# A change to a kernel

A Trainium2 kernel in raw Bass. Each change is traced through the code before it is run; then its result is given, and at the end why.

## The inputs

From the reference program:

~~~python
D_MODEL = 1024
BATCH = 1
SEQ = 1024
DEPTH = 2
DEC_BATCH = 8
DEC_SEQ = 4
PAST_LEN = 1024
PAGE_SIZE = 128
HEAD_DIM = 128
N_MEM = 256
ML_HEADS = 4
ML_W = ML_HEADS * HEAD_DIM
ML_CHUNK = 128
GM_GROUPS = 4
GM_GW = 128
GM_W = GM_GROUPS * GM_GW
GM_CHUNK = 128
AT_HEADS = 8
AT_KV_HEADS = 2
AT_W = AT_HEADS * HEAD_DIM
KV_W = AT_KV_HEADS * HEAD_DIM
IDX_HEADS = 8
IDX_DIM = 64
TOPK_MAX = 256
Q_BLOCK = 128
XA_HEADS = 4
XA_W = XA_HEADS * HEAD_DIM
ROPE_THETA = 500000.0
ROPE_FRAC = 4
NORM_EPS = 1e-6
N_EVEN = (DEPTH + 1) // 2
N_ODD = DEPTH // 2
EVEN_SPLITS = (ML_W, ML_W, ML_W, ML_W, ML_HEADS, ML_HEADS, ML_W,
               GM_W, GM_W, GM_W,
               XA_W, XA_W)
ODD_SPLITS = (AT_W, KV_W, KV_W, AT_W,
              IDX_HEADS * IDX_DIM, IDX_HEADS, IDX_DIM,
              XA_W, XA_W)
EVEN_IN = sum(EVEN_SPLITS)
ODD_IN = sum(ODD_SPLITS)
EVEN_OUT = ML_W + GM_W + XA_W
ODD_OUT = AT_W + XA_W
kernel_name = 'hybrid_mlstm_gmlp_dsa_decoder_step'
~~~

The reference program's inputs, by name, type and shape:

~~~text
x_prompt: float32 [1, 1024, 1024]
x_sample: float32 [8, 4, 1024]
state_mlstm_C: float32 [1, 8, 4, 128, 128]
state_mlstm_n: float32 [1, 8, 4, 128]
state_mlstm_m: float32 [1, 8, 4]
cache_attn_k: float32 [1, 80, 128, 2, 128]
cache_attn_v: float32 [1, 80, 128, 2, 128]
cache_idx_k: float32 [1, 80, 128, 64]
cache_mem_k: float32 [2, 8, 256, 4, 128]
cache_mem_v: float32 [2, 8, 256, 4, 128]
page_table: int32 [8, 8]
mem_prompt: float32 [1, 256, 1024]
norm_even: float32 [1, 1024]
w_in_even: float32 [1, 1024, 5128]
b_if_even: float32 [1, 8]
mlstm_hnorm: float32 [1, 512]
gmlp_ln_g: float32 [1, 512]
gmlp_ln_b: float32 [1, 512]
gmlp_w: float32 [1, 4, 128, 128]
gmlp_b: float32 [1, 4, 128]
w_out_even: float32 [1, 1536, 1024]
norm_odd: float32 [1, 1024]
w_in_odd: float32 [1, 1024, 4168]
attn_qn: float32 [1, 128]
attn_kn: float32 [1, 128]
w_out_odd: float32 [1, 1536, 1024]
w_mem_kv: float32 [2, 1024, 1024]
mem_qn: float32 [2, 128]
mem_kn: float32 [2, 128]
~~~

## The kernel

This version passes the check below. Parts that the changes do not touch are left out, as marked.

~~~python
import concourse.bass as bass
from concourse import mybir
from contextlib import ExitStack
import numpy as np
F32 = mybir.dt.float32
F32R = mybir.dt.float32r
ALU = mybir.AluOpType
ACT = mybir.ActivationFunctionType
AX = mybir.AxisListType
P = 128
D = 1024
KC = D // P
SEQ = 1024
NB, NT = 8, 4
# ... lines 15 to 37 left out
class Stage:
# ... lines 39 to 48 left out
    def sem(self, name, n=None):
# ... lines 50 to 52 left out
        self.nums.append(sem.num)
# ... lines 54 to 60 left out
    def clear(self):
        runs = []
        for n in sorted(self.nums):
            if runs and runs[-1][1] == n:
                runs[-1][1] = n + 1
            else:
                runs.append([n, n + 1])
        for lo, hi in runs:
            self.nc.all_engine_barrier(sems_to_clear=range(lo, hi))
    def block(self, last=False):
        self.ctx.callback(self.clear_range if last else self.clear)
# ... lines 72 to 84 left out
def products(pe, out, terms):
    last = len(terms) - 1
    for k, ((xh, xl), (wh, wl)) in enumerate(terms):
        pe.matmul(out, xh, wh, start=(k == 0), stop=False)
        pe.matmul(out, xh, wl, start=False, stop=False)
        ins = pe.matmul(out, xl, wh, start=False, stop=(k == last))
# ... lines 91 to 99 left out
    link(G.affine_select(out=t, in_=t, compare_op=op, fill=fill, base=base, pattern=pattern, channel_multiplier=mult))
# ... lines 101 to 146 left out
    at = 3584 + CW * (q - EARLY_SLICES[0])
# ... lines 148 to 369 left out
def follow(plan, units, dense, amid={}, **streams):
# ... lines 371 to 389 left out
def front0_plan():
    plan = [[] for _ in range(92)]
    plan[0] = ["norm"] * 3
    for s in range(1, 8):
        plan[s].append("norm")
    for s in range(1, 19):
        plan[s].append("keys")
    for s in range(10, 13):
        plan[s].append("gates")
    for s in range(19, 37):
        plan[s].append("mem")
    for s in range(20, 26):
        plan[s].append("rows")
    plan[36].append("turn")
    for s in range(37, 53):
        plan[s].append("cached")
    for s in range(53, 62):
        plan[s].append("state")
    for s in range(61, 79):
        plan[s].append("chunk")
    for s in range(79, 92):
        plan[s].append("mlp")
    return plan
def layer0_front(nc, c, a, o):
# ... lines 414 to 424 left out
    plan = front0_plan()
    with Stage(nc, "layer0") as s:
# ... lines 427 to 432 left out
        S, X = s.sb("scratch", [P, 7232]), c.scratch
# ... lines 434 to 464 left out
        before, fade = s.sb("m_before", [NH, 16]), s.sb("fade", [NH, 16])
# ... lines 466 to 548 left out
        def smp(ap):
# ... lines 550 to 567 left out
        def _(sp):
# ... lines 569 to 617 left out
            def loads_rows():
# ... lines 619 to 636 left out
                sp.dma_start(o[7][0].rearrange("b h -> h b"), smp(m)[:, :, NT - 1]).then_inc(mst, 16)
# ... lines 638 to 794 left out
            def load_gu(i):
                t = tile_at(i)
                last = late_gate(i)
                if i >= 2 and not last:
# ... lines 799 to 801 left out
                sp.wait_ge(*stored_by(unit_of(E_U if last else E_GB, t)))
                sp.dma_start(u_of(i)[0:rows_in(t), :], c.h_even[cols_in(t), E_U:E_U + CW]).then_inc(gu_in[2 if last else i % 2], 16)
                if not last:
# ... lines 805 to 862 left out
        def _(pool):
# ... lines 864 to 879 left out
            made = Link(pool, c.made)
            def rstds():
                for n in range(RAW):
                    load_w(n)
                first_constants(G, c, made)
# ... lines 885 to 898 left out
            def keys():
                others = other_constants(G, c, made)
# ... lines 901 to 1007 left out
        def _(pe):
# ... lines 1009 to 1034 left out
            def norms():
                yield
                pe.wait_ge(c.made, 2)
# ... lines 1038 to 1046 left out
            def keys():
# ... lines 1048 to 1056 left out
                for p in range(16):
# ... lines 1058 to 1066 left out
                    if p == 3:
                        pe.wait_ge(c.made, CONSTANTS)
# ... lines 1069 to 1078 left out
            def gate_rows():
                pe.wait_ge(ifd, 1)
                N = TOK // 3
# ... lines 1082 to 1345 left out
        def _(act):
# ... lines 1347 to 1396 left out
            def keys():
# ... lines 1398 to 1402 left out
                for p in range(16):
                    l = p // 8
                    if p == 3:
                        act.wait_ge(c.made, CONSTANTS)
# ... lines 1407 to 1539 left out
        def _(dve):
# ... lines 1541 to 1621 left out
            def keys():
# ... lines 1623 to 1630 left out
                for p in range(16):
                    if p == 3:
                        dve.wait_ge(c.made, CONSTANTS)
# ... lines 1634 to 1645 left out
            def gate_rows():
                N = TOK // 3
# ... lines 1648 to 1651 left out
            def rows():
# ... lines 1653 to 1671 left out
                for j in range(NT):
                    mp = smp(m)[:, :, j - 1] if j else before[:, NB:2 * NB]
                    link(V.tensor_tensor(smp(m)[:, :, j], mp, smp(lf)[:, :, j], ALU.add))
                    link(V.tensor_tensor(smp(m)[:, :, j], smp(m)[:, :, j], smp(li)[:, :, j], ALU.max))
                    if j:
                        link(V.tensor_tensor(smp(b)[:, :, j], smp(b)[:, :, j - 1], smp(lf)[:, :, j], ALU.add))
                    else:
                        link(V.tensor_copy(smp(b)[:, :, 0], smp(lf)[:, :, 0]))
# ... lines 1680 to 1684 left out
                for lo, view, n in ((0, chunks, P), (NB, smp, NT)):
# ... lines 1686 to 1893 left out
            def weights(i):
# ... lines 1895 to 1911 left out
            def chunk():
# ... lines 1913 to 1917 left out
                weights(1)
                yield
                for i in range(1, T1):
# ... lines 1921 to 1931 left out
                    if i + 1 < T1:
                        weights(i + 1)
# ... lines 1934 to 1983 left out
def front_plan():
    UNITS = 8 * (TILES + 1)
    plan = [[] for _ in range(UNITS + 1)]
    plan[0] = ["norm"] * 3
    for s in range(1, 8):
        plan[s].append("norm")
    for s in range(2, 12):
        plan[s].append("prep")
    amid = {}
    for s in range(12, 16):
        amid[s] = ["smp"]
        plan[s].append("smp")
    plan[16].append("smp")
    plan[17].append("smp")
    for s in range(18, 27):
        amid[s] = ["index"]
        plan[s].append("index")
# ... lines 2001 to 2007 left out
    for s in range(62, 72):
        plan[s].append("find")
    for s in range(62, 73):
        plan[s].append("qk")
    return plan, amid
def layer1_front(nc, c, a, o):
# ... lines 2014 to 2031 left out
    plan, amid = front_plan()
    with Stage(nc, "front") as s:
# ... lines 2034 to 2038 left out
        S = c.scratch
# ... lines 2040 to 2059 left out
        smp = c.bias_smp[0:SMP, 0:N]
# ... lines 2061 to 2141 left out
        def _(sp):
# ... lines 2143 to 2245 left out
            def loads_qk():
# ... lines 2247 to 2260 left out
                sp.dma_start(c.bias_rows[:, :, :], bc(smp, 1, 8)).then_inc(b_out, 16)
# ... lines 2262 to 2283 left out
            follow(plan, UNITS, dense, amid, norm=loads_norm(), prep=stores_prep(), smp=loads_smp(), index=loads_first(), find=idle(),
# ... lines 2285 to 2293 left out
        def _(pool):
# ... lines 2295 to 2424 left out
            follow(plan, UNITS, dense, amid, norm=rstds(), prep=rotates(), smp=doubles(), index=blocks(), find=idle(), mem=squares_mem(),
                   cached=squares_cached(), qk=heads_ready(), copy=idle(), cached_copy=idle(), decide=idle())
        @block.tensor
        def _(pe):
# ... lines 2429 to 2656 left out
            follow_halves(plan, UNITS, half, amid, norm=norms(), prep=preps(), smp=smps(), index=pairs, find=idle(), mem=mems(), cached=cacheds(),
                          qk=first_heads(), copy=idle(), cached_copy=idle(), decide=idle())
        @block.scalar
        def _(act):
# ... lines 2661 to 2758 left out
            def finds():
# ... lines 2760 to 2779 left out
                above(len(BY_DVE), LAST, SMP, smp)
# ... lines 2781 to 2787 left out
                for n, v in enumerate([rows_at(i) for i in BY_DVE] + [smp] + [rows_at(i) for i in BY_ACT if i not in LATE_TIES]):
# ... lines 2789 to 2875 left out
            follow(plan, UNITS, dense, amid, norm=squares(), prep=copies(), smp=smps(), index=relus(), find=finds(), mem=mems(), cached=exps_of_cached(),
# ... lines 2877 to 2879 left out
        def _(dve):
# ... lines 2881 to 2977 left out
            def smps():
# ... lines 2979 to 3010 left out
                V.tensor_copy(smp[:, 0:PAST], psA[0:SMP, :]).then_inc(xsr2, 1)
                V.tensor_copy(smp[:, PAST:N], psB[0:SMP, 0:NT]).then_inc(xsr2, 1)
                dve.wait_ge(xsr2, 2)
                link(V.tensor_tensor(smp[:, PAST:N], smp[:, PAST:N], ok[:, :], ALU.mult))
                link(V.tensor_scalar(ok[:, :], ok[:, :], 1.0, -CUT, ALU.subtract, ALU.mult))
                link(V.tensor_tensor(smp[:, PAST:N], smp[:, PAST:N], ok[:, :], ALU.add))
                yield
            def adds():
                for i, hs in PARTS:
# ... lines 3020 to 3029 left out
                    if hs[-1] == IH - 1:
                        own = c.bias[:, bias_at(i + 1) - P:bias_at(i + 1)]
                        link(V.tensor_tensor(own, own, c.lid_qk[:, :], ALU.min))
# ... lines 3033 to 3082 left out
            def finds():
                mine = [(COL[i], P, rows_at(i), flags_at(i)) for i in BY_DVE] + [(LAST, SMP, smp, flags_smp)]
# ... lines 3085 to 3140 left out
                todo = [(COL[i], P, rows_at(i)) for i in BY_DVE] + [(LAST, SMP, smp)] + [(COL[i], P, rows_at(i)) for i in BY_ACT if i not in LATE_TIES]
# ... lines 3142 to 3181 left out
                yield
                for k in range(TILES + 1):
                    if k < TILES:
                        maxima(k)
                    yield
                    if k:
                        outs(k - 1)
                    if k + 1 < TILES:
                        sums(k + 1)
                    yield
            def copies_of_mems():
                for k in range(TILES + 1):
                    if k:
                        back(k - 1)
                    yield
                    yield
            def gated_rows():
                dve.wait_ge(vmix, NB)
                dve.wait_ge(g_in[0], 16 * 5)
                for g in range(NH):
                    e = slice(P * g, P * g + P)
                    ins = V.tensor_tensor(gx[0][0:SMP, e], psA[own_rows(g), 512:512 + P], gx[0][0:SMP, e], ALU.mult)
                ins.then_inc(yd, 1)
            def each_rstd():
                dve.wait_ge(rs, T1)
                for g in range(NH):
                    ins = V.tensor_copy(rows_rstd[own_rows(g), :], mss[0][0:SMP, g:g + 1])
                link(ins)
            def copies_of_cached():
                yield
                for b in range(NB):
                    dve.wait_ge(ktr, 2 * b + 2)
                    if b == 0:
                        dve.wait_ge(od, TILES)
                    V.tensor_scalar(ckT[:, :, P:2 * P], heads(psC[:, 512:1024]), qn[:, 0:1], None, ALU.mult).then_inc(kcd, 1)
                    yield
                while True:
                    yield
            def cacheds():
                sums(TILES)
                dve.wait_ge(qe, T1)
                dve.wait_ge(ystored[1], 16 * 4)
                dve.wait_ge(qt, TILES)
                for g in range(NH):
                    ins = V.tensor_tensor(qTm[:, g, :, :], bc(qTs[:, g, :], 1, NB), c.seq_cols[:, :, :], ALU.mult)
                ins.then_inc(masked, 1)
                dve.wait_ge(qn_in, 16)
                yield
                for b in range(NB):
                    if b == 1:
                        each_rstd()
                    yield
                maxima(TILES)
                dve.wait_ge(ex, T1)
                V.reciprocal(rows_tot[:, :], rows_tot[:, :]).then_inc(rcp, 1)
                dve.wait_ge(rcp, T1)
                V.tensor_scalar(pr[:, 0:MEM], pr[:, 0:MEM], rows_tot[:, :], None, ALU.mult).then_inc(pn, 1)
                yield
                dve.wait_ge(pt, T1)
                for j in range(MC):
                    V.tensor_tensor(pTm[j], bc(heads(psC[:, P * j:P * j + P]), 2, NB), bc(c.seq_cols[:, :, :], 1, NH), ALU.mult).then_inc(pm, 1)
                for _ in range(5):
                    yield
                gated_rows()
                yield
            follow(plan, UNITS, dense, amid, norm=norms(), prep=idle(), smp=smps(), index=adds(), find=finds(), mem=mems(), cached=cacheds(),
                   qk=idle(), copy=copies_of_mems(), cached_copy=copies_of_cached(), decide=decides())
            dve.wait_ge(nsd, NOW)
def bias_at(i):
    return P * i * (i + 1) // 2
def rotate(eng, link, x, half, table, tmp, rows, n):
    cos, sin = (bc(table[0:rows, j, :], 1, n) for j in range(2))
    x1, x2 = x[:, :, 0:half], x[:, :, half:2 * half]
    t = [tmp[0:rows, j] for j in range(4)]
    eng.tensor_tensor(t[0], x1, cos, ALU.mult)
    eng.tensor_tensor(t[1], x2, sin, ALU.mult)
    eng.tensor_tensor(t[2], x2, cos, ALU.mult)
    link(eng.tensor_tensor(t[3], x1, sin, ALU.mult))
    eng.tensor_tensor(x1, t[0], t[1], ALU.subtract)
    link(eng.tensor_tensor(x2, t[2], t[3], ALU.add))
# ... lines 3262 to 3277 stand in the diff
def layer1_back(nc, c, a, o):
    T1, L, B = TILES + 1, TILES, TILES
    SC = HD ** -0.5
    QK, H10, N = (QH + KVH) * HD, QH + KVH, PAST + NT
    JOBS, UNITS, KRING, TRING, RAW = QH * B, 16, 4, 6, 4
    HALVES = (slice(0, 512), slice(512, 1024))
    TILE, PREP = [L] + list(range(L)), [0, L] + list(range(1, L))
    at_prep = lambda t: PREP.index(t)
    rows_in = lambda t: P if t < TILES else SMP
    cols_in = lambda t: slice(P * t, P * t + rows_in(t))
    block_of = lambda g: g // QH
    width = lambda g: (block_of(g) + 1) * P
# ... lines 3290 to 3296 stand in the diff
    plan = back_plan()
    with Stage(nc, "back") as s:
        with Stage(nc, "back_first") as first:
            G = first.sb("smp", [P, 2 * OUT_CHUNKS * D])
            F = first.sb("scratch", [P, 7168])
        wh, wl = (s.sb(n, [P, OUT_CHUNKS, D], F32R) for n in ("w_hi", "w_lo"))
        yt = [s.sb(f"yT{u}", [P, 3072], F32R) for u in range(2)]
        s.sb("scratch_end", [P, 1024])
        X = c.scratch
        kT, v = s.sb("kT", [P, KVH, TOK]), s.sb("v", [P, T1, KVH * HD])
        rt = c.rope
        sm, pT, qT = ([F[:, 1024 * u:1024 * u + 1024] for u in us] for us in ((0, 1, 2), (3, 4), (5, 6)))
        gc = [c.keysT[1][:, :, :].rearrange("p h m -> p (h m)"), c.vals[1][:, :, :].rearrange("p m n -> p (m n)")]
        pT = [t.rearrange("p (k q) -> p k q", q=P) for t in pT]
        qT = [t.rearrange("p (h q) -> p h q", q=P) for t in qT]
        mx, neg, tot, rec = ([s.sb(f"{n}{u}", [P, w]) for u in range(r)] for n, w, r in (
            ("max", 2, 3), ("neg", 1, 3), ("total", 1, 4), ("rec", 1, 2)))
        minus = s.sb("minus_scale", [P, 1])
        sq = X[:, 2560:3840]
        qk, gam, tmp, ssq = c.qk, c.qk_gam, c.qk_tmp, c.qk_ssq
        WH, WL = G[:, 0:OUT_CHUNKS * D], G[:, OUT_CHUNKS * D:2 * OUT_CHUNKS * D]
        kp = [[c.key_page(r, p) if r < 2 else WH[:, 1024 * r + 256 * p:1024 * r + 256 * p + 256] for p in range(4)] for r in range(KRING)]
        skT = [(WH[:, 4096 + 1024 * u:5120 + 1024 * u] if u < 2 else WL[:, 2048 + 1024 * u:3072 + 1024 * u]).rearrange("p (n k) -> p n k", n=KVH)
               for u in range(TRING)]
        qz = WH[:, 6144:8192].rearrange("p (n b q) -> p n b q", n=KVH, b=NB)
        xr = WH[:, 8192:8192 + 2 * N].rearrange("p (r k) -> p r k", r=2)
        pn = WH[:, 10304:10368].rearrange("p (r k) -> p r k", r=2)
        pnT = WH[0:SMP, 10368:10624].rearrange("p (r q) -> p r q", r=2)
        vp = [of[:, at:at + 2048].rearrange("p (g n) -> p g n", g=PAGES) for of, at in (
            (WL, 0), (WL, 2048), (WH, 0), (WH, 2048), (WL, 4096), (WL, 6144), (WL, 0), (WL, 2048))]
        by_pool = lambda u: (2, 3) if u % 2 == 0 else (3,)
        spT = WL[:, 8192:10240].rearrange("p (r k q) -> p r k q", r=2, k=PAGES)
        gs = WL[0:4 * NT, 10240:12288].rearrange("p (n b d) -> p n b d", n=KVH, b=NB)
        eq, cum = WL[:, 8192:8960], WL[:, 8960:9728]
        ties, need = s.sb("ties", [P, 1]), s.sb("need", [P, 1])
        own = s.sb("own", [P, 2, NB])
        smx, sneg, stot = s.sb("smp_max", [P, 2, 3]), s.sb("smp_neg", [P, 2]), s.sb("smp_total", [P, 2])
        raw = c.raw
        yb, x = ([X[:, at + w * u:at + w + w * u] for u in range(2)] for at, w in ((0, 1536), (3072, D)))
        yh, yl = ([t[:, at:at + 1536].rearrange("p (k q) -> p k q", q=P) for t in yt] for at in (0, 1536))
        psS, psX = s.ps("s", 1024), s.ps("x", 1024)
        psT, psO = c.banks[:, 0:1024], c.banks[:, 1024:2048]
        bankO, bankQ, bankX, bankY, bankZ = psO[:, 0:512], psO[:, 512:1024], psX[:, 0:512], psX[:, 512:1024], psT[:, 512:1024]
        kq_in, vp_in, w_in = s.pool_sem("kp_by_pool_in", KRING), s.pool_sem("vp_by_pool_in", 3), s.pool_sem("w_in", RAW)
        qk_in, v_in, kst = s.sem("qk_in", 2), s.sem("v_in", 4), s.sem("k_stored", 2)
        squ, red, rq, qtr, qcp, dch, pch = (s.sem(n) for n in (
            "squares", "sums", "rotated", "q_transposed", "q_copied", "dve_chain", "pool_chain"))
        rsd, rq2 = s.sem("rstd"), s.sem("rotated_by_dve")
        chosen, biased = s.sem("late_ties_chosen"), s.sem("late_bias")
        made, vst, outs = s.sem("made"), s.sem("v_stored"), s.sem("outs")
        g_in, stored = s.sem("gate_in", 2), s.sem("y_stored", 2)
        ss, md, ng, ex, tr, te, od, rc, yd = (s.sem(n) for n in (
            "scores", "masked", "neg_max", "exps", "p_transposed", "pT_copied", "mixed", "reciprocal", "y"))
        b_in, gs_in = s.sem("bias_in"), s.sem("smp_gate_in")
        kp_in, vq_in, va_in = s.sem("kp_in", KRING), s.sem("vp_by_sp_in", 2), s.sem("vp_by_act_in", 2)
        ktr, kca, kcd, sc2, ye, nsc, sng, sex, pns, spt, spa, spd, pvd, sy, sst = (s.sem(n) for n in (
            "k_transposed", "kT_by_act", "kT_by_dve", "smp_scores", "smp_scores_read", "new_scores", "smp_neg_max", "smp_exps",
            "smp_p_normed", "smp_p_transposed", "smp_pT_by_act", "smp_pT_by_dve", "smp_mixed", "smp_y", "smp_y_stored"))
        wsd = s.sem("weights_split")
        y_in, x_in, ytr, yhi, ylo, mm, add, fin = (s.sem("y_in", 2), s.sem("x_in", 2), s.sem("y_transposed"), s.sem("upper"), s.sem("lower"),
                                                   s.sem("products"), s.sem("sums_added"), s.sem("out_stored", 2))
        block = s.block(last=True)
        def groups(g):
            n = block_of(g) + 1
            return [(k, min(4, n - k)) for k in range(0, n, 4)]
        first_group = [sum(len(groups(j)) for j in range(g)) for g in range(JOBS + 1)]
        def by_token(rows, at, n, t):
            at += 4 * HD * n
            return rows[SEQ:TOK, at:at + 4 * HD].rearrange("(b t) d -> t b d", b=NB)[t].rearrange("b (g d) -> g b d", g=4)
        def wait_rotated(eng, p):
            if p == 2:
                eng.wait_ge(rq2, 1)
            else:
                eng.wait_ge(rq, p - 2)
        def value_page(eng, b, p):
            page = eng.value_load(c.page_ids[0:1, PAGES * b + p:PAGES * b + p + 1], min_val=0, max_val=a["cache_attn_v"].shape[1] - 1)
            return a["cache_attn_v"][0, bass.ds(page, 1)].rearrange("o s h d -> (o s) (h d)")
        def x_rows(t):
            return c.x1[cols_in(t), :]
        def out_rows(t):
            return o[1].rearrange("b t d -> (b t) d") if t == L else o[0][0, cols_in(t), :]
        @block.sync
        def _(sp):
            n_pool = a["cache_attn_k"].shape[1]
            def load_qk(p):
                t, u = PREP[p], p % 2
                if p >= 4:
                    sp.wait_ge(qtr, 3 * (p - 3))
                    sp.wait_ge(kst[u], 16 * (p // 2 - 1))
                sp.dma_start(qk[u][0:rows_in(t), :], c.h_odd[cols_in(t), 0:QK]).then_inc(qk_in[u], 16)
                load_value(p)
            def load_value(p):
                t, u = PREP[p], p % 2
                sp.dma_start(v[0:rows_in(t), t, :], c.h_odd[cols_in(t), O_KV + KVH * HD:O_KV + 2 * KVH * HD]).then_inc(v_in[p % 4], 16)
            def store_kv(p):
                t, u = PREP[p], p % 2
                wait_rotated(sp, p)
                sp.dma_start(o[9][0, 0, cols_in(t)].rearrange("t h d -> t (h d)"), qk[u][0:rows_in(t), QH * HD:QK]).then_inc(kst[u], 16)
                store_value(p)
            def store_value(p):
                t, u = PREP[p], p % 2
                vo = o[10][0, 0, cols_in(t)].rearrange("t h d -> t (h d)") if t < TILES else o[13][0].rearrange("b t h d -> (b t) (h d)")
                sp.wait_ge(v_in[p % 4], 16 * (p // 4 + 1))
                sp.dma_start(vo, v[0:rows_in(t), t, :]).then_inc(vst, 16)
            def load_k(u):
                r, (gr, hf, _) = u % KRING, unit(u)
                if u >= KRING:
                    sp.wait_ge(ktr, 2 * (u - KRING + 1))
                for p in range(4 - len(by_pool(u))):
                    at = PAGES * seq_of(u) + 4 * hf + p
                    page = sp.value_load(c.page_ids[0:1, at:at + 1], min_val=0, max_val=n_pool - 1)
# ... lines 3408 to 3415 stand in the diff
                load_k(3)
                load_qk(3)
                for r in range(2):
                    sp.dma_start(xr[:, r, :], c.bias_rows[4 * NT * r:4 * NT * r + 4 * NT].rearrange("q m k -> (q m) k")).then_inc(b_in, 16)
                store_value(0)
                store_value(1)
                for todo in STEPS:
                    for p, step in todo:
                        if step == TURN[p]:
                            store_kv(p)
                        if step == TURN[p] + 2 and p + 2 < T1:
                            load_qk(p + 2)
                    yield
            def smps():
                def load_v(b, pages):
                    for p in pages:
                        sp.dma_start(vp[b][:, p, :], value_page(sp, b, p)).then_inc(vq_in[b // 2 - 1 if b < 7 else 0], 16)
                for u in range(UNITS + 7):
                    if u + KRING < UNITS:
                        load_k(u + KRING)
                    if 12 <= u < 14:
                        n = u - 12
                        for t in range(NT):
                            sp.dma_start(gs[4 * t:4 * t + 4, n], by_token(c.h_odd, O_GC, n, t)).then_inc(gs_in, 16)
                    if u == UNITS:
                        sp.wait_ge(ktr, 2 * UNITS)
                    if UNITS <= u < UNITS + 2:
                        load_v(3, range(4 * (u - UNITS), 4 * (u - UNITS) + 4))
                    if u == UNITS + 2:
                        sp.wait_ge(sc2, 4)
                    if UNITS + 2 <= u < UNITS + 4:
                        load_v(5, range(4 * (u - UNITS - 2), 4 * (u - UNITS - 2) + 4))
                    yield
                for w in range(2 * NB):
                    if w == 4:
                        sp.wait_ge(pvd, 1)
                        sp.wait_ge(vq_in[0], 16 * PAGES)
                        load_v(7, range(PAGES))
                    yield
            def jobs():
                for g in range(JOBS + 3):
                    i, h = divmod(g, QH)
                    if h == 2 and i:
                        sp.wait_ge(yd, QH * i)
                        sp.dma_start(c.y_odd[cols_in(i - 1), 0:QH * HD], gc[(i - 1) % 2]).then_inc(stored[(i - 1) % 2], 16)
                    if h == 3 and i + 1 < B:
                        if i:
                            sp.wait_ge(stored[(i + 1) % 2], 16 * ((i + 1) // 2))
                        sp.dma_start(gc[(i + 1) % 2], c.h_odd[cols_in(i + 1), O_GC:O_GC + QH * HD]).then_inc(g_in[(i + 1) % 2], 16)
                    yield
            def weights():
                yield
                yield
                sp.wait_ge(sy, 4)
                for n in range(KVH):
                    for t in range(NT):
                        sp.dma_start(by_token(c.y_odd, 0, n, t), gs[4 * t:4 * t + 4, n]).then_inc(sst, 16)
                for _ in range(17):
                    yield
                for j in range(2):
                    load_y(j)
                    load_x(j)
                while True:
                    yield
            def load_y(j):
                t, u = TILE[j], j % 2
                if j == 0:
                    sp.wait_ge(sst, 16 * 2 * 4)
                    sp.wait_ge(qtr, 3 * (T1 - 2))
                    sp.wait_ge(kst[0], 16 * 4)
                    sp.wait_ge(kst[1], 16 * 3)
                else:
                    sp.wait_ge(stored[t % 2], 16 * (t // 2 + 1))
                    if j >= 2:
                        sp.wait_ge(ytr, 3 * (j - 1))
                sp.dma_start(yb[u][0:rows_in(t), :], c.y_odd[cols_in(t), :]).then_inc(y_in[u], 16)
            def load_x(j):
                t, u = TILE[j], j % 2
                if j >= 2:
                    sp.wait_ge(fin[u], 16 * (j // 2))
                sp.dma_start(x[u][0:rows_in(t), :], x_rows(t)).then_inc(x_in[u], 16)
            def store_out(j):
                t, u = TILE[j], j % 2
                if j == T1 - 1:
                    for n, e in enumerate(HALVES):
                        sp.wait_ge(add, j + n + 1)
                        sp.dma_start(out_rows(t)[:, e], x[u][:, e]).then_inc(fin[u], 16)
                    return
                sp.wait_ge(add, j + 1)
                sp.dma_start(out_rows(t), x[u][0:rows_in(t), :]).then_inc(fin[u], 16)
            def outputs():
                yield
                yield
                for j in range(T1):
                    if j + 2 < T1:
                        load_y(j + 2)
                    store_out(j)
                    if j + 2 < T1:
                        load_x(j + 2)
                    yield
            follow(plan, 0, None, prep=preps(), smp=smps(), job=jobs(), ties=idle(), weights=weights(), out=outputs())
            sp.wait_ge(fin[0], 16 * 6)
            sp.wait_ge(fin[1], 16 * 4)
            sp.wait_ge(vst, 16 * T1)
        @block.gpsimd
        def _(pool):
            G = nc.gpsimd
            link = Link(pool, pch)
            n_pool = a["cache_attn_v"].shape[1]
            def preps():
                G.memset(minus[:, :], -SC).then_inc(made, 1)
                load_last_k(2)
                load_last_k(3)
# ... lines 3529 to 3540 stand in the diff
                        y = heads(qk[u][0:rows, :], H10)
                        at = step - 1
                        if at == 0:
                            pool.wait_ge(red, p - 1)
# ... lines 3545 to 3550 stand in the diff
                            continue
                        if at == 1:
                            for lo, hi, j, n in ((0, QH * HD, 0, QH), (QH * HD, QK, 1, KVH)):
                                part = heads(qk[u][0:rows, lo:hi], n)
                                link(G.tensor_tensor(part, part, bc(gam[0:rows, j, :], 1, n), ALU.mult))
                        if at == 2:
# ... lines 3557 to 3562 stand in the diff
                    pool.wait_ge(ktr, 2 * (u - KRING + 1))
                for p in by_pool(u):
                    at = PAGES * seq_of(u) + 4 * hf + p
                    page = pool.value_load(c.page_ids[0:1, at:at + 1], min_val=0, max_val=n_pool - 1)
                    src = a["cache_attn_k"][0, bass.ds(page, 1)].rearrange("o s h d -> (o s) (h d)")
                    pool.dma_start(kp[r][p], src).then_inc(kq_in[r], 16)
            def load_v(b, pages):
                for p in pages:
                    pool.dma_start(vp[b][:, p, :], value_page(pool, b, p)).then_inc(vp_in[b // 2 - 1], 16)
            def smps():
                for u in range(UNITS + 7):
                    if u + KRING < UNITS:
                        load_last_k(u + KRING)
                    if 12 <= u < 16:
                        load_v(2, range(2 * (u - 12), 2 * (u - 12) + 2))
                    if u == UNITS:
                        pool.wait_ge(sc2, 4)
                    if UNITS <= u < UNITS + 4:
                        load_v(4, range(2 * (u - UNITS), 2 * (u - UNITS) + 2))
                    yield
                for w in range(2 * NB):
                    if w == 4:
                        pool.wait_ge(pvd, 1)
                        load_v(6, range(PAGES))
                    yield
            def weights():
                pool.wait_ge(ktr, 2 * (UNITS - 2))
                for w in range(RAW):
                    load_slice(w)
                yield
                yield
                for w in range(2 * OUT_CHUNKS):
                    if w + RAW < 2 * OUT_CHUNKS:
                        load_slice(w + RAW)
                    yield
            def load_slice(w):
                if w >= RAW:
                    pool.wait_ge(wsd, w - RAW + 1)
                k, half = divmod(w, 2)
                pool.dma_start(raw[w % RAW], a["w_out_odd"][:, k, 512 * half:512 * half + 512]).then_inc(w_in[w % RAW], 16)
            follow(plan, 0, None, prep=preps(), smp=smps(), job=idle(), ties=idle(), weights=weights(), out=idle())
        @block.tensor
        def _(pe):
            T = nc.tensor
            def preps():
                for todo in STEPS:
                    for p, step in todo:
                        rows, u, j = rows_in(PREP[p]), p % 2, step - TURN[p]
                        if j < 0:
                            continue
                        wait_rotated(pe, p)
                        pe.wait_ge(qcp, 3 * p + j)
                        for h in range(4 if j < 2 else KVH):
                            at = P * (4 * j + h)
                            ins = T.transpose(bankQ[:, rows * h:rows * h + rows], qk[u][0:rows, at:at + P], c.ident[0:rows, 0:rows])
                        ins.then_inc(qtr, 1)
                    yield
            def turned(u):
                r = u % KRING
                if u >= 2:
                    loads = u // KRING + (r >= 2)
                    pe.wait_ge(kp_in[r], 16 * (4 - len(by_pool(u))) * loads)
                    pe.wait_ge(kq_in[r], 16 * len(by_pool(u)) * loads)
                else:
                    pe.wait_ge(qcp, 3)
                for n, (bank, copied) in enumerate(((bankX, kca), (bankZ, kcd))):
                    pe.wait_ge(copied, u)
                    for p in range(4):
                        ins = T.transpose(bank[:, P * p:P * p + P], kp[r][p][:, HD * n:HD * n + HD], c.ident[:, :])
                    ins.then_inc(ktr, 1)
            def smp_scores(m):
                pe.wait_ge(kca, 4 * m + 4)
                pe.wait_ge(kcd, 4 * m + 4)
                if m == 0:
                    pe.wait_ge(qcp, 6)
                pe.wait_ge(ye, m)
                for n in range(KVH):
                    for q in range(4):
                        u, e = 4 * m + q, slice(32 * q, 32 * q + 32)
                        ins = T.matmul(bankY[e, :], qz[:, n, seq_of(u), e], skT[u % TRING][:, n, :], start=(n == 0), stop=(n == 1),
# ... lines 3643 to 3793 left out
            follow(plan, 0, None, prep=preps(), smp=smps(), job=jobs(), ties=idle(), weights=idle(), out=outputs())
        @block.scalar
        def _(act):
# ... lines 3797 to 3803 left out
            def preps():
# ... lines 3805 to 3810 left out
                act.wait_ge(made, 2)
# ... lines 3812 to 3818 left out
                for todo in STEPS[2:]:
                    for p, step in todo:
# ... lines 3821 to 3824 left out
                        j = step - TURN[p]
# ... lines 3826 to 3902 left out
            follow(plan, 0, None, prep=preps(), smp=smps(), job=jobs(), ties=late_biases(), weights=idle(), out=outputs())
        @block.vector
        def _(dve):
# ... lines 3906 to 3929 left out
            def smps():
# ... lines 3931 to 3952 left out
                dve.wait_ge(made, 11)
                link(V.reciprocal(stot[:, :], stot[:, :]))
                for gr in range(2):
                    V.tensor_scalar(xr[:, gr, :], xr[:, gr, :], stot[:, gr:gr + 1], None, ALU.mult).then_inc(pns, 1)
                    dve.wait_ge(pns, 2 * gr + 1)
                    V.tensor_tensor(pn[:, gr, :].rearrange("p (b j) -> p b j", j=NT), bc(xr[:, gr, PAST:N], 1, NB), bc(own[:, gr, :], 2, NT), ALU.mult)\
# ... lines 3959 to 4001 left out
            def jobs():
                dve.wait_ge(made, 1)
# ... lines 4004 to 4025 left out
            def weights():
# ... lines 4027 to 4062 left out
            follow(plan, 0, None, prep=preps(), smp=smps(), job=jobs(), ties=late_ties(), weights=weights(), out=outputs())
# ... lines 4064 to 4069 left out
def decoder(nc, a, o, stop=99):
    c = Names()
    with Stage(nc, "all") as st, nc.allow_non_contiguous_dma(reason="columns of a few hundred elements"):
# ... lines 4073 to 4083 left out
        c.one = st.sb("one", [P, 1])
# ... lines 4085 to 4097 left out
        S, H = c.scratch, QH + KVH
# ... lines 4099 to 4107 left out
        with Stage(nc, "even") as E:
# ... lines 4109 to 4112 left out
            c.made = st.sem("made")
# ... lines 4114 to 4166 left out
~~~

## The check

Each version is built for the chip and then run in the instruction-level simulator with its race detector on. The run must end, and the outputs must be finite and agree with the reference within bounds. A version can fail by a data race, a semaphore race, a deadlock, NaN or inf, wrong values, a read of memory that it has not written, or a refusal by the build. The simulator fills memory that was never written with NaN and refuses most reads of bytes that still belong to an earlier tile.

## Change 1, to the kernel above

~~~diff
--- before.py
+++ after.py
@@ -3262,16 +3262,15 @@
 LATE_TIES = (5, 4)
 def back_plan():
     plan = [[] for _ in range(77)]
-    for s in range(1, 40):
-        plan[s].append("smp")
-    for s in range(57):
-        plan[s].append("prep")
-    for g in range(67):
-        plan[g].append("job")
-    for s in (3, 5, 7, 9, 10, 11, 13, 15, 17, 18):
+    for s in range(67):
+        order = ("smp", "job", "prep") if 2 <= s < 5 else ("prep", "job", "smp") if 18 <= s < 21 else ("smp", "prep", "job")
+        last = {"smp": 40, "prep": 57, "job": 67}
+        plan[s] += [what for what in order if s < last[what] and (s or what != "smp")]
+    for s in (5, 6, 8, 9, 10, 11, 13, 14, 16, 18):
         plan[s].append("ties")
     for s in range(39, 65):
-        plan[s].append("weights")
+        if s != 48:
+            plan[s] += ["weights"] * (1 + (s == 51))
     for s in range(66, 77):
         plan[s].append("out")
     return plan
@@ -3290,7 +3289,7 @@
     halves = lambda g: [(k, min(512, width(g) - k)) for k in range(0, width(g), 512)]
     first_half = [sum(len(halves(j)) for j in range(g)) for g in range(JOBS + 1)]
     START = {p: max(1, 8 * p - 18) for p in range(2, T1)}
-    TURN = {p: 4 if p == 2 else 6 for p in START}
+    TURN = {p: 4 if p == 2 else 7 if p == 4 else 6 for p in START}
     STEPS = [[(p, s - START[p]) for p in range(2, T1) if 0 <= s - START[p] < TURN[p] + 3] for s in range(57)]
     unit = lambda u: (u // 8, u // 4 % 2, u % 4)
     seq_of = lambda u: 4 * (u // 8) + u % 4
@@ -3408,8 +3407,8 @@
                     src = a["cache_attn_k"][0, bass.ds(page, 1)].rearrange("o s h d -> (o s) (h d)")
                     sp.dma_start(kp[r][p], src).then_inc(kp_in[r], 16)
             def preps():
+                load_qk(2)
                 load_k(2)
-                load_qk(2)
                 load_value(0)
                 load_value(1)
                 sp.dma_start(gc[0], c.h_odd[cols_in(0), O_GC:O_GC + QH * HD]).then_inc(g_in[0], 16)
@@ -3529,12 +3528,6 @@
                 pool.wait_ge(made, 1)
                 G.memset(qz, 0.0).then_inc(made, 1)
                 pool.wait_ge(made, 2)
-                G.memset(own[:, :, :], 0.0).then_inc(made, 1)
-                for b in range(NB):
-                    q = b % 4
-                    pool.wait_ge(made, 3 + b)
-                    G.memset(own[32 * q:32 * q + 32, b // 4, b:b + 1], 1.0).then_inc(made, 1)
-                pool.wait_ge(made, 3 + NB)
                 for todo in STEPS:
                     for p, step in todo:
                         rows, u = rows_in(PREP[p]), p % 2
@@ -3545,6 +3538,7 @@
                             link(G.tensor_tensor(ssq[u][0:rows, :], ssq[u][0:rows, :], c.half[0:rows, 0:H10], ALU.pow))
                             if p == 2:
                                 pool.sem_inc(rsd, 1)
+                                mark_own()
                                 continue
                             link(G.tensor_tensor(y, y, bc(ssq[u][0:rows, :], 2, HD), ALU.mult))
                         if p == 2:
@@ -3557,6 +3551,13 @@
                             rotate(G, link, y, HD // 8, rt[:, PREP[p]], tmp, rows, H10)
                             pool.sem_inc(rq, 1)
                     yield
+            def mark_own():
+                G.memset(own[:, :, :], 0.0).then_inc(made, 1)
+                for b in range(NB):
+                    q = b % 4
+                    pool.wait_ge(made, 3 + b)
+                    G.memset(own[32 * q:32 * q + 32, b // 4, b:b + 1], 1.0).then_inc(made, 1)
+                pool.wait_ge(made, 3 + NB)
             def load_last_k(u):
                 r, (gr, hf, _) = u % KRING, unit(u)
                 if u >= KRING:
~~~

### Trace

1. Hunks in order.
 - `back_plan`: same trips for "smp", "prep" and "job". The order is smp, job, prep for s = 2..4 and prep, job, smp for s = 18..20. The "ties" steps move. "weights" skips s = 48 and doubles at 51.
 - `TURN[4]`: 6 to 7. It touches `qtr`, `qcp`, `kst`, bankQ, `qk[0]`, and the slots of `STEPS`.
 - sync `preps`: `load_qk(2)` before `load_k(2)`, touching `qk_in[0]`, `v_in[2]`, `kp_in[2]`.
 - gpsimd `preps`: the `own` memsets leave the head.
 - gpsimd, p == 2, at == 0: `mark_own()` after `pool.sem_inc(rsd, 1)`.
 - New function `mark_own`: the same memsets and waits on `made`.

2. Trip counts of the plan. "smp": `s or what != "smp"` with s < 40 gives 1..39, 39 trips. The sync `smps` yields 16 + 7 = 23 times, then 2 * NB = 16 times, so 39. "prep" gets 57 and "job" 67, as before. "ties" has ten entries before and after. "weights": s = 39..64 is 26 entries; minus one, plus one, still 26. Pool needs 2 + 2 * 12 = 26, since OUT_CHUNKS is 12 (1536 columns of y over 128). No generator falls short or overruns.

3. Does job before prep at s = 2..4 starve a job? The next tile made by prep is p = 2, with START 1 and TURN 4, so the tensor transposes j = 0, 1, 2 fall at s = 5, 6, 7. `PREP[2]` is tile 1, first used by job 8. At s = 2..4 the tensor engine meets `if j < 0: continue` and has no prep work. Jobs 0..4 are of block 0, whose q comes from p = 0, outside `STEPS`. Sync's prep at these steps has step 1..3, neither TURN 4 nor 6. Pool's job stream is idle, so its own order does not change. Every engine is driven by the same plan, so a wait of one stream on its partner stream at step s cannot be behind a later stream on that partner. The Vector and Scalar bodies of `jobs` and `preps` are left out; the printed lines show no same-step need of a job for prep.

4. The second window, s = 18..20. The smp trips are u = 17..19. Sync at u = 17 issues `load_v(3, 4..7)`, and at u = 18 waits `sc2` 4 and loads `vp[5]`. Pool at u = 17..19 issues `load_v(4, ...)` after `sc2` 4 awaited at u = 16, s = 17. Could prep or job now placed ahead block on these? Prep p = 4 has START 14, steps 4, 5, 6 at these slots; on sync no step equals TURN 7 or 9, and the tensor engine has j < 0. Sync's jobs are g = 18..20: g = 18 gives i = 2, h = 2, waiting `yd` 16; g = 19 waits `stored[1]` 16, raised by its store at g = 10. `yd` comes from jobs, and no printed job wait involves the smp softmax. The smp loads only move later, and later loads keep their guards `ktr` 32 and `sc2` 4.

5. Does a new order break shared memory? bankQ serves prep and bankX, bankY, bankZ appear in the smp lines; the guards there include `copied` (u) and `ye` (m), counts within their stream, and for the first units `qcp` 3 and 6. The jobs' use of psT is left out. The aliased `eq`/`cum` (WL 8192..9728) lie over `spT` (WL 8192..10240). The last tie step is 18 both before and after, and smp at s = 18 already preceded ties. The smp work of 19 and 20 still follows it. This alias is not tightened.

6. Are ties late for their consumers? `LATE_TIES` is (5, 4); block 4 starts at job 32. The last trip stays 18, well before. Their Scalar partner `late_biases` rides the same slots, so `chosen` and `biased` keep partner order.

7. TURN[4] = 7. START[4] = 14, steps 0..9, s = 14..23. Transposes at 21, 22, 23, waiting `qcp` 12, 13, 14, which p = 3 (s = 12..14) and the copies of j = 0, 1 supply. Tile 3 is needed from job 24. For p = 2 the last transpose is s = 7 against job 8; here 23 against 24, the same margin, in the same default order. p = 5 starts at 22, so s = 23 holds p = 4 step 9 and p = 5 step 1; s = 7 held p = 2 step 6 and p = 3 step 1, the same pairing. The two use `qk[0]` and `qk[1]`. Rows of `STEPS` are ordered by p, so `qtr` and `qcp` keep their order.

8. Reload of `qk[0]`. `load_qk(6)` runs at step TURN + 2 = 9, s = 23, waiting `qtr` 9 and `kst[0]` 32. `qtr` 9 is p = 4's third transpose, issued by the tensor engine at s = 23. Does that transpose need sync's later work? It needs `wait_rotated` (`rq` 2, pool at s about 17) and `qcp` 14, neither from sync at s = 23. `kst[0]` 32 needs `store_kv(4)`, issued at s = 21. The reload is ordered after every reader, and p = 6 starts only at s = 30.

9. Weights. Trips 0..8 are at s = 39..47, trip 9 at 49, 10 at 50, 11 and 12 at 51, trip 13 at 52 as before. Pool's trip 2 + w loads slice w + 4 after `wsd` w + 1, which depends on loads already four slices back, so doubling cannot close a cycle with Vector. Sync's `load_y(0)` is trip 19, s = 58, unchanged; `kst[0]` 64 covers p = 2, 4, 6, 8 with the last at s = 52, and `qtr` 21 is reached at s = 54.

10. Sync's start. `load_qk(2)` has p < 4, hence no wait; `load_k(2)` has u < KRING, hence no wait. Their destinations are `qk[0]`, `v` and WH 2048 up; semaphores are disjoint. Neither call guarded the other, and swapping only changes issue order. Each DMA is counted in 16s on its own slot semaphore.

11. `mark_own`. p = 2, at = 0 is s = 2, run once, before `continue`. `made` stands at 2 after `pool.wait_ge(made, 2)`. The full memset raises 3; b = 0 waits 3 and raises 4; b = 7 waits 10 and raises 11; the final wait is 3 + 8 = 11. Each partial memset waits for the former, which the Trainium skill's GPSIMD page requires where cores' writes depend. Partition starts are 0, 32, 64, 96. Can the delay hang anybody? Pool first waits `red` 1 at that spot, as before; Scalar's wait is `made` 2 and jobs' is `made` 1, both met earlier. Vector's `dve.wait_ge(made, 11)` stands in its softmax after the scores, many steps after s = 2, and `red` 1 comes from Vector's prep before that. `own` is read after this wait only, in the printed lines.

12. Weighing. Counts, aliases and reload guards all hold. The riskiest new access is the late write of `own`, closed by `dve.wait_ge(made, 11)`; next is the reload of `qk[0]` at s = 23, closed by `sp.wait_ge(qtr, 3 * (p - 3))`. The remaining risk is in the unprinted Vector and Scalar streams, where a reordered job or smp might have leaned on a neighbour's wait. The forecast is a pass.

Verdict before the run: it passes the check (chance of passing: 80 in 100).

### Result

The version passed the check.

## Why change 1 passed

A near version failed with a data race:

~~~text
RaceCondition: Serialization hazard (Pool instruction with Q7 core 0 writing SBUF partitions 96-111 then Pool instruction with Q7 core 6 writing SBUF partitions 96-111): the earlier instruction is Pool instruction #524 and engine Pool is only synchronized with Pool instructions through #523 when the current instruction issues; two Q7 cores both reading, or both writing, the same 16 SBUF partitions at the same time can corrupt data and hang the Pool engine (seen on trn2 hardware). Make the Pool engine wait for the earlier instruction's completion before it issues the current one.
Earlier instruction:
[cut]
~~~

From that version to this one:

~~~diff
--- before.py
+++ after.py
@@ -3558,4 +3558,5 @@
                     pool.wait_ge(made, 3 + b)
                     G.memset(own[32 * q:32 * q + 32, b // 4, b:b + 1], 1.0).then_inc(made, 1)
+                pool.wait_ge(made, 3 + NB)
             def load_last_k(u):
                 r, (gr, hf, _) = u % KRING, unit(u)
~~~

The easy place to break is the moved set of `own` memsets. `for b in range(NB)` ends at b = 7, so q = 3 and the last memset starts at partition 96. Counted from that start, Q7 core 0 writes 96-111. Pool's next compute instruction starting at partition 0 has core 6 write the same partitions.

For p == 2, Pool leaves each step through `continue`. The next compute is therefore likely p = 3's `ALU.pow` on `ssq[1]` at s = 7. It covers 128 rows and comes behind only DMAs, the `value_load`s of their pages and waits on other semaphores. The message does not name the pair. A different buffer does not help, because the hazard is about partitions.

`pool.wait_ge(made, 3 + NB)` waits for 11 = 2 + 1 + 8, the last memset's completion, before Pool issues anything more. The near version lacks only that line. Its message says Pool is synchronized "through #523" while #524 is the earlier instruction. This fits the waits inside the loop, which cover every memset but the last. In the kernel before the change the same wait stood after the same loop.

The deciding rule, two cores writing the same 16 partitions, comes from the message, which reports it as seen on trn2 hardware. The GPSIMD page adds that consecutive Pool instructions are no barrier between cores, but its stated case is a read of another core's write.

The trace in hindsight. The forecast was right. Step 11 decided it, but only in part. It counted the final wait to 11 and then closed `own` by Vector's `dve.wait_ge(made, 11)`, never asking what Pool issues next. Step 12 repeats that choice.

Step 4 is false at "raised by its store at g = 10". That store has i = 1 and raises `stored[0]`; `stored[1]` is raised at g = 18, still before the wait at g = 19. Step 11 is also false where it says the page "requires" the waits "where cores' writes depend": the page speaks of a read of another core's write.

Steps 3, 4, 5 and 11 leaned on left-out Vector or Scalar lines. The pass settles for the checker the doubt about the reordered streams.

To carry over. When a Pool memset on a partition slice is moved, count Q7 cores from its start partition and check that a wait or an explicit drain on Pool covers its completion before its next compute instruction with another start in which a different core writes the same 16 partitions, even on another buffer.
